# A change to a kernel

A Trainium2 kernel in raw Bass. Each change is traced through the code before it is run; then its result is given, and at the end why.

## The inputs

From the reference program:

~~~python
D_MODEL = 1024
BATCH = 1
SEQ = 256
DEPTH = 1
ATTN_HEADS = 8
ATTN_KV_GROUPS = 2
HEAD_DIM = 64
IDX_HEADS = 4
IDX_DIM = 64
TOPK_MAX = 256
Q_BLOCK = 128
NUM_BUCKETS = 32
MAX_DISTANCE = 128
HGRN_HEADS = 4
HGRN_DIM = 128
HGRN_CHUNK = 64
CONV_W = 512
CONV_K = 3
D_FF = 4 * D_MODEL
ATTN_W = ATTN_HEADS * HEAD_DIM
KV_W = ATTN_KV_GROUPS * HEAD_DIM
HGRN_W = HGRN_HEADS * HGRN_DIM
N_BRANCH = 3
EPS = 1e-6
SPLITS = (ATTN_W, KV_W, KV_W,
          IDX_HEADS * IDX_DIM, IDX_DIM, IDX_HEADS,
          HGRN_W, HGRN_W, HGRN_W, HGRN_W,
          CONV_W, CONV_W, CONV_W,
          N_BRANCH * D_MODEL)
D_IN_PROJ = sum(SPLITS)
DEPTH_2 = 2
CHUNK = 64
QBLOCK = 128
H_FOX = 8
H_CHK = 8
N_LEFT_CHUNKS = 8
BAND = (N_LEFT_CHUNKS + 1) * CHUNK
REL_CLIP = 256
N_REL = CHUNK - 1 + REL_CLIP + 1
FORGET_BIAS = 3.0
H_SB = 8
H_MLA = 8
Q_LORA = 384
KV_LORA = 256
NOPE_DIM = 64
ROPE_DIM = 32
V_DIM = 64
ROPE_THETA = 10000.0
D_FF_2 = 4 * D_MODEL
N_EVEN = (DEPTH_2 + 1) // 2
def setup_inputs(seed=0):
    out = dict(first_inputs(seed))
    for name, value in second_inputs(seed + 1).items():
        if name != "x":
            out[name + "_2"] = value
    return out
def setup_inputs(seed=0):
    import zlib
    import numpy as np
    out = dict(_drawn_inputs(seed))
    spreads = {}
    factors = {'q_norm_g': 8.0,
     'k_norm_g': 8.0,
     'hgrn_norm_g': 8.0,
     'ln_mlp_g': 3.003,
     'norm_mix_2': 2.672,
     'rel_bias_2': 4.986,
     'q_norm_2': 8.0,
     'kv_norm_2': 7.033}
    for name, (base, spread) in spreads.items():
        noise = np.random.default_rng([zlib.crc32(name.encode()), seed]).standard_normal(out[name].shape)
        drawn = base * np.exp(spread * noise) if base else spread * noise
        out[name] = __import__('jax').numpy.asarray(drawn.astype(out[name].dtype))
    for name, factor in factors.items():
        out[name] = (out[name] * factor).astype(out[name].dtype)
    return out
~~~

## The kernel

This version passes the check below. Parts that the changes do not touch are left out, as marked.

~~~python
from contextlib import ExitStack
import concourse.bass as bass
import numpy as np
from concourse import mybir
F32 = mybir.dt.float32
F32R = mybir.dt.float32r
I32 = mybir.dt.int32
ALU = mybir.AluOpType
ACT = mybir.ActivationFunctionType
AX = mybir.AxisListType
P = 128
S = 256
TT = S // P
# ... lines 14 to 27 left out
HB = 32
NHB = S // HB
# ... lines 30 to 71 left out
C_ID, C_FLIP, C_TRI, C_ONE, C_NSUF, C_NONE, C_Z, C_CM, C_Z2, C_CK, C_ST, C_BD = (P * i for i in range(12))
# ... lines 73 to 90 left out
def model(nc, stream, const, small, pos, relb, rb2, gfin, x_in, scratch, decay, out):
    with ExitStack() as ctx:
# ... lines 93 to 95 left out
        def sem(name):
            if name not in sems:
                sems[name] = ctx.enter_context(nc.semaphore(name))
            return sems[name]
# ... lines 100 to 105 left out
        Y = [sb("y_hi", [P, 2, 4, S], F32R), sb("y_lo", [P, 2, 4, S], F32R)]
# ... lines 107 to 111 left out
        posi = sb("posi", [P, TT], I32)
        arena = sb("arena", [P, ARENA])
        ps = ctx.enter_context(nc.psum_tensor("ps", [P, 8, 512], F32))
        W0, W1, W2, W3 = 4, 5, 6, 7
        at = [0]
        def area(n, start=None):
            if start is not None:
                at[0] = start
            v = arena[:, at[0]:at[0] + n]
            at[0] += n
            assert at[0] <= ARENA, at[0]
            return v
        def c3(ap, **k):
            return ap.rearrange("p (a b) -> p a b", **k)
        def cs(col, n=P):
            return cst[:, col:col + n]
        hz = c3(area(1024, 0), a=4)
        hqf = c3(area(1024), a=4)
        hin = c3(area(1024), a=TT)
        hE = area(1024)
        hW = area(1024)
        hF = area(1024)
# ... lines 134 to 140 stand in the diff
        cbT = c3(area(1024), a=4)
        hgt = c3(area(1024), a=TT)
        gate = c3(area(2048), a=TT)
        qraw = c3(area(1024), a=TT)
        kvw = c3(area(520), a=TT)
        after_kvw = at[0]
        qTd = c3(area(1024), a=4)
        kTd = area(256)
# ... lines 149 to 154 stand in the diff
        ho = c3(hF, a=TT)
        mixed = c3(arena[:, after_kvw - 520 - 1024:after_kvw - 520 + 1024], a=TT)
        o_all = c3(hqf.rearrange("p a b -> p (a b)"), a=TT)
        gates = {0: gate, 2: gate, 1: c3(att, a=TT)}
        cv_y = cbT
        t5_row = att[0:8, 0:384]
        iqk = c3(hX[:, 0:768], a=3)
        ir0 = c3(hE[:, 0:512], a=4)
        ir1 = c3(hW, a=4)
        isc = hF[:, 0:384]
        imask = hF[:, 384:768]
        Hank = gate.rearrange("p a b -> p (a b)").rearrange("p (a b) -> p a b", a=8)
        crossed = att[:, 0:1024].rearrange("p (a b c) -> p a b c", a=2, b=2)
        summed = att[:, 1024:2048].rearrange("p (a b c) -> p a b c", a=2, b=2)
# ... lines 169 to 171 left out
        fq = c3(area(1024, a2), a=4)
        fk = c3(area(1024), a=4)
        fv = c3(area(1024), a=TT)
        bq = c3(area(1024), a=4)
        bk = c3(area(1024), a=4)
        bv = c3(area(1024), a=TT)
        assert at[0] < after_kvw
# ... lines 179 to 184 left out
        cqt = c3(area(768, a2), a=TT)
        ckt = c3(area(576), a=TT)
        sq = c3(area(1024), a=4)
        sk = c3(area(1024), a=4)
        sv = c3(area(1024), a=TT)
        qtk = c3(area(1536), a=TT)
        kfl = c3(area(1536), a=TT)
        vnt = c3(area(1024), a=TT)
        rot = c3(area(64), a=TT)
        rtmp = area(512)
        sbt = c3(area(768), a=2)
        sba = [c3(bm[:].rearrange("p a b -> p (a b)")[:, 768 * p:768 * p + 768], a=2) for p in range(4)]
        sbn = c3(area(768), a=2)
        assert at[0] < after_kvw, (at[0], after_kvw)
# ... lines 199 to 204 left out
        rsB = kTd
        junk = qTd.rearrange("p a b -> p (a b)")[:, 0:512]
# ... lines 207 to 211 left out
        st20 = stat[:, 8:28]
# ... lines 213 to 222 left out
        hdT = stat[:, 200:232]
# ... lines 224 to 238 left out
        for n in JOBS:
            pair_of[n] = c % 2
            c += {"M": HALVES, "O": 2}.get(JOBS[n]["kind"], 1)
# ... lines 242 to 246 left out
        STEPS = 6
        def heads(a, n):
            h, i = divmod(n, 3)
            t = min(i, 1)
            pairs = (2 * h, 2 * h + 1) if i == 0 else (2 * h + i - 1,)
            return t, [(p, j, p + 4 * j if a == 0 else 2 * p + j) for p in pairs for j in range(2)]
        def mx_at(n):
            return (0, 4, 6, 8, 12, 14)[n]
# ... lines 255 to 261 stand in the diff
        steps_ab.update({(23, 0): [(2, -1)], (23, 1): [(2, 0)], (24, 0): [(2, 1)]})
        for n, at in enumerate(((25, 1), (26, 0), (26, 1), (27, 0), (27, 1), (28, 0))):
            steps_ab[at] = [(2, n + 2)]
        steps_cd = {(24 + (n + 1) // 2, (n + 1) % 2): [(3, n)] for n in range(-1, 8)}
        SB_SCORES = {8: 0, 11: 1, 14: 2, 17: 3}
        SB_SUMS = {u + 2: p for u, p in SB_SCORES.items()}
        MIX_LAST = last_unit(f"u{BRANCHES[2]}1")
        END_PARTS = [(0, slice(0, 512)), (0, slice(512, D)), (1, slice(0, 512)), (1, slice(512, 768)), (1, slice(768, D))]
# ... lines 270 to 275 left out
        def _(sp):
# ... lines 277 to 315 left out
            for t in range(TT):
                for half in range(2):
                    sp.wait_ge(sem("y_out"), 2 * t + half + 1)
                    c = slice(half * 512, (half + 1) * 512)
# ... lines 320 to 322 left out
        def _(pe):
# ... lines 324 to 373 left out
                m.then_inc(sem("used"), 1)
# ... lines 375 to 394 left out
                            m.then_inc(sem("used"), 1)
# ... lines 396 to 403 left out
            def tr(o, i, n=P):
                return pe.transpose(o, i, cst[0:n, C_ID:C_ID + n])
            def turn_x(i, half):
                for b in (2 * half, 2 * half + 1):
                    for t in range(TT):
                        if b == 2 * half:
                            pe.wait_ge(sem("x_ok"), 4 * (i - 1) + TT * half + t + 1)
                        for k in (2 * b, 2 * b + 1):
                            m = tr(ps[:, W0 + b, (k % 2) * S + t * P:(k % 2) * S + (t + 1) * P],
                                   x[:, t, k * P:(k + 1) * P])
                    m.then_inc(sem("n_tr"), 1)
            def turn_mixed(half):
                pe.wait_ge(sem("mixed"), 5 + half)
                for b in (2 * half, 2 * half + 1):
                    for k in (2 * b, 2 * b + 1):
                        for t in range(TT):
                            m = tr(ps[:, W0 + b, (k % 2) * S + t * P:(k % 2) * S + (t + 1) * P],
                                   mixed[:, t, k * P:(k + 1) * P])
                    m.then_inc(sem("mx_tr"), 1)
            def first_turn():
                for t in range(TT):
                    pe.wait_ge(sem("n_x"), t + 1)
                    for k in range(4):
                        m = tr(ps[:, W0 + k, t * P:(t + 1) * P], x_n[:, t, k * P:(k + 1) * P])
# ... lines 428 to 430 left out
            def second_turn():
                pe.wait_ge(sem("n_lo"), 2)
                for b in (2, 3):
                    for t in range(TT):
                        if b == 2:
                            pe.wait_ge(sem("n_x"), TT + t + 1)
                        for k in (2 * b, 2 * b + 1):
                            m = tr(ps[:, W0 + b, (k % 2) * S + t * P:(k % 2) * S + (t + 1) * P],
# ... lines 439 to 452 left out
                m.then_inc(sem("used"), 1)
            x_n = arena[:, 0:2048].rearrange("p (a b) -> p a b", a=TT)
            def att_logits(a, n, q, k):
                t, hs = heads(a, n)
                N = STEPS * a + n
# ... lines 458 to 465 left out
                m.then_inc(sem("att_qk"), 1)
            def att_turn(a, n):
                N = STEPS * a + n
# ... lines 469 to 471 left out
                for c in range(4):
                    m = tr(ps[:, W2, c * P:(c + 1) * P], Pb[:, n % 2, c * P:(c + 1) * P])
                m.then_inc(sem("att_tr"), 1)
            def att_values(a, n, v):
                t, hs = heads(a, n)
                N = STEPS * a + n
                pe.wait_ge(sem("att_ptc"), N + 1)
                if n in (0, 3) and N >= 1:
                    pe.wait_ge(sem("y_lo"), Y_DONE[a] + n // 3)
                for kt in range(t + 1):
                    for i, (p, j, h) in enumerate(hs):
                        c = i * (t + 1) + kt
                        at = p % 2 * S + t * P
                        m = pe.matmul(ps[64 * j:64 * j + 64, W3, at:at + P], v(h, kt),
                                      PTb[:, n % 2, c * P:(c + 1) * P], start=kt == 0, stop=kt == t)
                m.then_inc(sem("att_pv"), 1)
            def att_step(a, n, q, k, v):
                if n < STEPS - 1:
# ... lines 490 to 492 left out
                if 1 <= n <= STEPS:
                    att_turn(a, n - 1)
            def tok_to_feat(src):
                for b in range(2):
                    for k in (2 * b, 2 * b + 1):
                        for t in range(TT):
                            m = tr(ps[:, W0 + b, (k % 2) * S + t * P:(k % 2) * S + (t + 1) * P],
                                   src[:, t, k * P:(k + 1) * P])
# ... lines 501 to 506 left out
            pe.wait_ge(sem("id_in"), 32)
            first_turn()
            def dsa_q(h, t):
                g = slice(64 * (h // 4), 64 * (h // 4) + 64)
                return qTd[g, h % 4, t * P:(t + 1) * P]
            def dsa_k(h, w):
# ... lines 513 to 556 stand in the diff
                seq += [(name, k, h_all) for k in range(JOBS[name]["n"])]
            for nm in GATE_JOBS:
                X = h_all if nm[0] == "g" else y_of((0, 0, 1)[int(nm[1])])
                seq += [(nm, k, X) for k in range(JOBS[nm]["n"])]
            for u, (name, k, X) in enumerate(seq):
                if u in (2, 3):
                    pe.wait_ge(sem("n_lo"), u + 1)
                if name in ("u20", "u10", "u00") and k == 0:
                    pe.wait_ge(sem("y_lo"), {"u00": 2, "u20": 4, "u10": 6}[name])
# ... lines 566 to 576 left out
                if u == 11:
                    pe.wait_ge(sem("evac"), evac_no["iqk"] + 1)
                    pe.wait_ge(sem("t5_row"), 1)
                    for t in range(TT):
                        w = P * (t + 1)
                        for h in range(4):
                            g = slice(64 * (h % 2), 64 * (h % 2) + 64)
# ... lines 584 to 586 left out
                if u == 13:
                    pe.wait_ge(sem("qk_n"), 1)
                    pe.wait_ge(sem("idx_r"), 2)
                    for t in range(TT):
                        m = tr(ps[:, W0, t * P:(t + 1) * P], kvw[:, t, 0:P])
                    for j in range(4):
                        for t in range(TT):
                            m = tr(ps[:, W1 + j // 2, (j % 2) * S + t * P:(j % 2) * S + (t + 1) * P],
                                   qraw[:, t, j * P:(j + 1) * P])
                    m.then_inc(sem("qk_tr"), 1)
                if u in steps_a:
# ... lines 598 to 607 stand in the diff
            for name in ("wo0", "wo1"):
                for k in range(4):
                    if name == "wo0":
                        pe.wait_ge(sem("mx_lo"), k + 1)
                    unit(name, k, lambda kt, t: (Y8[0][:, mixed_at(kt), t * P:(t + 1) * P],
                                                    Y8[1][:, mixed_at(kt), t * P:(t + 1) * P]),
# ... lines 614 to 616 left out
            def mlp(i):
# ... lines 618 to 637 left out
                                m.then_inc(sem("used"), 1)
# ... lines 639 to 658 left out
                        m.then_inc(sem("used"), 1)
# ... lines 660 to 673 left out
                        m.then_inc(sem("used"), 1)
                        if g == NG - 1 and k == 2 and i < 2:
                            turn_x(2 * i + 2, 0)
                def down_last(u):
                    for t in range(TT):
                        for half in range(2):
# ... lines 680 to 684 left out
                            whole, left, right = slice(0, 512), slice(0, S), slice(S, 512)
                            pieces = [(ps[:, W0 + TT * half + t, :], whole, False)]
                            if half == 1 and t == 1:
                                pieces = [(ps[:, W3, left], left, False), (ps[:, 0, left], right, True)]
# ... lines 689 to 724 left out
                    m.then_inc(sem("used"), 1)
            def out_job(name, i, a, plan, first):
# ... lines 727 to 731 left out
                pe.wait_ge(sem("y_lo"), Y_DONE[a] + 1)
# ... lines 733 to 736 left out
                pe.wait_ge(sem("y_lo"), Y_DONE[a] + 2)
# ... lines 738 to 783 left out
            pe.wait_ge(sem("y_lo"), Y_DONE[1] + 2)
# ... lines 785 to 791 left out
            def sb_scores(p):
# ... lines 793 to 799 left out
                for keys, queries in ((slice(0, P), slice(0, S)), (slice(P, S), slice(P, S))):
                    at = keys.start + queries.start
# ... lines 802 to 806 left out
            def sb_sums(p):
                for j in range(2):
                    pe.wait_ge(sem("sb_nl"), 2 * p + j + 1)
                    for n in (sbn_hi, sbn_lo):
                        pe.matmul(ps[:, W0 + j, 0:3 * P], nsuf_r, n[:, j, :], start=False, stop=True,
                                  skip_group_check=True)
                for j in range(2):
                    m = pe.matmul(ps[:, W0 + j, P:S], cs(C_NONE), sbn[:, j, S:S + P], start=False, stop=True,
                                  skip_group_check=True)
                m.then_inc(sem("sb_r"), 1)
            def sb_values():
# ... lines 818 to 820 left out
                for p in range(4):
                    at = (p % 2) * S
# ... lines 823 to 885 left out
        def _(act):
            link_no = [0]
            def link(i):
                link_no[0] += 1
                i.then_inc(sem("act_link"), 1)
                act.wait_ge(sem("act_link"), link_no[0])
            def hi(u, r=0):
# ... lines 893 to 896 left out
                    act.wait_ge(sem("used"), r * 16 + (u - RING + 1))
                act.activation(whi[:, u % RING, :], raw[:, u % RAW, :], ACT.Copy).then_inc(sem("hi_done"), 1)
            def evac(name, dst, func=ACT.Copy, scale=1.0, wait=None, rows=None):
                j = JOBS[name]
                b = 2 * pair_of[name]
                act.wait_ge(sem("used"), last_unit(name) + 1)
                for s, v in wait or ():
                    act.wait_ge(sem(s), v)
                if j["kind"] == "F":
                    n = j["cols"] // P
                    src = ps[:, b:b + 2, :].rearrange("p a (b c) -> p (a b) c", b=2)[:, 0:n, :]
                else:
                    src = ps[:, b:b + 2, 0:j["cols"]]
                if name == "kn":
                    src = src.rearrange("p t (h n) -> p t h n", h=8)
                if rows is not None:
                    act.wait_ge(sem("n_rs"), rows)
                    act.activation(dst[:, 0, :], src[:, 0, :], func, scale=rs[:, 0:1])
                    act.activation(dst[:, 1, :], src[:, 1, :], func, scale=rs[:, 1:2]).then_inc(sem("evac"), 1)
                    return
                act.activation(dst, src, func, scale=scale).then_inc(sem("evac"), 1)
# ... lines 918 to 923 left out
            def squares(i, half):
                for t in range(TT):
                    c = TT * half + t
                    act.wait_ge(sem("x_ok"), 4 * (i - 1) + c + 1)
                    act.activation(junk, x[:, t, half * 512:(half + 1) * 512], ACT.Square,
                                   accum_out=ss[:, c:c + 1]).then_inc(sem("n_ss"), 1)
# ... lines 930 to 939 left out
            def att_step(a, n):
                def exps(n):
# ... lines 942 to 945 left out
                    if n >= 2:
                        act.wait_ge(sem("att_tr"), N - 1)
                    for i in range(len(hs)):
                        c = mx_at(n) + i
                        m = act.activation(Pb[:, n % 2, i * w:(i + 1) * w], Lb[:, n % 2, i * w:(i + 1) * w], ACT.Exp,
                                           bias=nmx[:, c:c + 1], accum_out=sums[:, c:c + 1])
                    m.then_inc(sem("att_exp"), 1)
                def copy(n):
                    N = STEPS * a + n
                    act.wait_ge(sem("att_tr"), N + 1)
                    if n >= 2:
                        act.wait_ge(sem("att_pv"), N - 1)
                    act.activation(PTb[:, n % 2, :], ps[:, W2, :], ACT.Copy).then_inc(sem("att_ptc"), 1)
# ... lines 959 to 962 left out
                if 0 <= n < STEPS:
                    exps(n)
            def o_hi(a, half):
                act.wait_ge(sem("att_pv"), STEPS * a + 3 * half + 3)
                act.activation(Y[0][:, Y_SLOT[a], 2 * half:2 * half + 2, :], c3(ps[:, W3, :], a=2),
                               ACT.Copy).then_inc(sem("o_hi"), 1)
            def y_hi(no, slot):
                for b in range(2):
                    act.wait_ge(sem("y_tr"), 2 * no + b + 1)
                    m = act.activation(Y[0][:, slot, 2 * b:2 * b + 2, :], ps[:, W0 + b, :], ACT.Copy,
# ... lines 973 to 975 left out
            for t in range(TT):
                act.wait_ge(sem(f"x_in{t}"), 16)
                act.activation(arena[:, 2048 + t * 512:2560 + t * 512], x[:, t, 0:512], ACT.Square,
                               accum_out=ss[:, t:t + 1]).then_inc(sem("n_ss"), 1)
# ... lines 980 to 983 left out
            def first_hi_x(k):
                act.wait_ge(sem("n_tr" if k % 2 else "f_tr"), k // 2 + 1)
                act.activation(hT[0][:, k, :], ps[:, W0 + k, 0:S], ACT.Copy,
# ... lines 987 to 996 left out
            L1 = {
                "aq": (qraw, ACT.Copy, 1.0, ()), "akv": (kvw, ACT.Copy, 1.0, ()), "iqk": (iqk, ACT.Copy, 1.0, ()),
                "hf": (hz, ACT.Copy, 1.0, ()), "hq": (hqf, ACT.Copy, 1.0, ()),
                "hi": (hin, ACT.Copy, 1.0, ()), "cc": (ccT, ACT.Copy, 1.0, ()), "ch": (chT, ACT.Copy, 1.0, ()),
                "cb": (cbT, ACT.Copy, 1.0, ()), "hg": (hgt, ACT.Copy, 1.0, ()),
# ... lines 1002 to 1007 left out
            def hi_mixed(b):
                act.wait_ge(sem("mx_tr"), b + 1)
                at = mixed_at(2 * b)
                act.activation(Y8[0][:, at:at + 2, :], ps[:, W0 + b, :], ACT.Copy).then_inc(sem("mx_hi"), 1)
            for u in range(JOBS["wo0"]["u0"]):
# ... lines 1013 to 1027 left out
                if u == 3:
                    act.wait_ge(sem("t5_ps"), 1)
                    act.activation(t5_row, ps[0:8, W0, 0:384], ACT.Copy).then_inc(sem("t5_row"), 1)
# ... lines 1031 to 1037 left out
                if u == 13:
                    act.wait_ge(sem("qk_tr"), 1)
                    act.activation(kTd, ps[:, W0, 0:S], ACT.Copy, scale=sml[:, G_K:G_K + 1])
                    act.activation(qTd, ps[:, W1:W1 + 2, :].rearrange("p a (b c) -> p (a b) c", b=2), ACT.Copy,
# ... lines 1042 to 1048 left out
                if u == E_FROM + 1:
                    act.wait_ge(sem("hg_e1"), 1)
                    link(act.activation(hE, hE, ACT.Exp))
                    act.activation(hE, hE, ACT.Ln, bias=bias1).then_inc(sem("hg_ln"), 1)
                if u == E_FROM + 7:
                    act.wait_ge(sem("hg_c"), 1)
                    link(act.activation(hz, hz, ACT.Exp, scale=-1.0))
                    act.activation(hF, hW, ACT.Exp, scale=-1.0)
                if u == E_FROM + 8:
                    link(act.activation(hdT, c3(hE, a=32)[:, :, HB - 1], ACT.Exp, scale=-1.0))
                    link(act.activation(hW, hW, ACT.Exp))
# ... lines 1060 to 1080 stand in the diff
                    link(act.activation(hE, hE, ACT.Ln, bias=bias1))
                    act.activation(hE, hE, ACT.Exp, scale=-1.0).then_inc(sem("hg_sg"), 1)
                    rsqrt(rs20[:, 0:8], nt20[:, 0:8], "hg_v", 1, "hg_r")
                if u == H_FROM + 17:
                    y_hi(0, 0)
                if u == H_FROM + 12:
                    act.wait_ge(sem("cv_y"), 1)
                    act.activation(Y[0][:, 1, :, :], cv_y, ACT.Copy).then_inc(sem("cv_hi"), 1)
# ... lines 1089 to 1096 left out
            def mlp(i):
                base = JOBS[f"mlp{i}"]["u0"]
                def up_crossed(half, u, r=0):
                    b = 2 * ((pair_of[f"mlp{i}"] + half) % 2)
                    act.wait_ge(sem("used"), r * 16 + u)
                    if half >= 2:
                        act.wait_ge(sem("m_sum"), r * 4 + (HALVES * i + half - 1))
                    act.activation(crossed[:, half % 2, :, :], ps[:, b:b + 2, S:2 * S],
                                   ACT.Copy).then_inc(sem("m_cross"), 1)
                def up_hi(half, r=0):
                    g, j = divmod(half, 2)
                    act.wait_ge(sem("m_sq"), r * 4 + (HALVES * i + half + 1))
                    if g >= 2:
                        act.wait_ge(sem("used"), r * 16 + (base + 8 * (g - 1) + 4))
                    act.activation(Y[0][:, g % 2, 2 * j:2 * j + 2, :], sqr[:, half % 2, :, :],
                                   ACT.Copy).then_inc(sem("m_hi"), 1)
# ... lines 1113 to 1148 left out
            def steps(plan, u, part):
                for a, n in plan.get((u, part), ()):
# ... lines 1151 to 1184 left out
            def sb_round(p):
                for j in range(2):
                    act.wait_ge(sem("sb_n"), 2 * p + j + 1)
                    act.activation(sbn_hi[:, j, :], sbn[:, j, :], ACT.Copy).then_inc(sem("sb_nh"), 1)
# ... lines 1189 to 1191 left out
            def sb_hi(c):
                act.wait_ge(sem("sb_v"), c + 1)
                act.activation(Y[0][:, 0, 2 * c:2 * c + 2, :], c3(ps[:, W2 + c, :], a=2), ACT.Copy).then_inc(sem("sb_hi"), 1)
            def la_squares(c):
                src = (cqt, ckt[:, :, 0:256])[c]
                act.wait_ge(sem("evac"), evac_no[("cq", "ckv")[c]] + 1)
                for t in range(TT):
                    n = src.shape[2]
                    at = 768 * c + t * n
                    m = act.activation(kfl.rearrange("p a b -> p (a b)")[:, at:at + n], src[:, t, :], ACT.Square,
                                       accum_out=st20[:, 2 * c + t:2 * c + t + 1])
                m.then_inc(sem("la_ss"), 1)
            def la_hi(c):
                act.wait_ge(sem("la_tr"), c + 1)
                for kt, (b, col) in enumerate(la_at[c]):
                    m = act.activation(latent[c][0][:, kt, :], ps[:, b, col:col + S], ACT.Copy,
                                       scale=sml[:, G_LAT[c] + kt:G_LAT[c] + kt + 1])
                m.then_inc(sem("la_hi"), 1)
            def ml_copy(c):
# ... lines 1211 to 1213 left out
                act.activation(dst[0:96, h:h + 4, :], ps[0:96, b:b + 2, :].rearrange("p a (b c) -> p (a b) c", b=2),
                               ACT.Copy, scale=scale).then_inc(sem("ml_T"), 1)
            for u in range(n3):
                if u == 2:
                    act.wait_ge(sem("c_in"), 16)
                    act.activation(unit_r, cs(C_ID), ACT.Copy)
                    act.activation(nsuf_r, cs(C_NSUF), ACT.Copy)
                    act.activation(mask_r, cs(C_ST), ACT.Copy).then_inc(sem("sb_c"), 1)
# ... lines 1222 to 1264 left out
            for t in range(TT):
                first, last = END_AT[t], END_AT[t + 1] - 1
                for i in range(first, last + 1):
                    _, c = END_PARTS[i]
                    act.wait_ge(sem("end_x"), i + 1)
                    act.activation(junk[:, 0:c.stop - c.start], x[:, t, c], ACT.Square,
                                   accum_out=end_ss[:, i:i + 1]).then_inc(sem("end_sq"), 1)
                    act.wait_ge(sem("end_sq"), i + 1)
                act.wait_ge(sem("end_v"), t + 1)
                r = rs[:, t:t + 1]
                link(act.activation(r, end_ss[:, last:last + 1], ACT.Ln, bias=nt[:, t:t + 1], scale=1.0 / D))
                act.activation(r, r, ACT.Exp, scale=-0.5).then_inc(sem("end_r"), 1)
# ... lines 1277 to 1283 stand in the diff
        @block.vector
        def _(dve):
            link_no = [0]
            def link(i):
                link_no[0] += 1
                i.then_inc(sem("dve_link"), 1)
                dve.wait_ge(sem("dve_link"), link_no[0])
# ... lines 1291 to 1327 left out
                dve.wait_ge(sem("used"), last_unit(name) + 1)
# ... lines 1329 to 1333 left out
                dve.wait_ge(sem("used"), JOBS[name]["u0"] + 2 * i + 2)
# ... lines 1335 to 1337 left out
            def keep_rsB(i):
                dve.wait_ge(sem("rsB_ps"), i)
                link(dve.tensor_copy(rsB, ps[:, W3, 0:S]))
            def att_step(a, n, bias):
                if not 0 <= n < STEPS:
                    return
                t, hs = heads(a, n)
                N = STEPS * a + n
                w = P * (t + 1)
                dve.wait_ge(sem("att_qk"), N + 1)
# ... lines 1348 to 1350 left out
                for i, (p, j, h) in enumerate(hs):
                    at = i // 2 * w
                    m = dve.tensor_tensor_reduce(Lb[:, n % 2, i * w:(i + 1) * w], ps[:, W0 + j, at:at + w],
# ... lines 1354 to 1357 left out
            def att_scale(a, n):
                N = STEPS * a + n
# ... lines 1360 to 1368 left out
            def o_lo(a, half):
                dve.wait_ge(sem("o_hi"), 2 * a + half + 1)
                kts = slice(2 * half, 2 * half + 2)
                dve.tensor_tensor(Y[1][:, Y_SLOT[a], kts, :], c3(ps[:, W3, :], a=2),
                                  Y[0][:, Y_SLOT[a], kts, :].bitcast(F32), ALU.subtract).then_inc(sem("y_lo"), 1)
            def att_slot(a, n, bias):
# ... lines 1375 to 1377 left out
                if 1 <= n <= STEPS:
                    att_scale(a, n - 1)
            def y_lo(no, slot):
                for b in range(2):
# ... lines 1382 to 1385 left out
                    m.then_inc(sem("y_lo"), 1)
# ... lines 1387 to 1449 left out
            def mix(no):
# ... lines 1451 to 1457 left out
                dve.wait_ge(sem("used"), last_unit(name) + 1)
                if no < 2:
                    dve.tensor_tensor(m, up, g, ALU.mult).then_inc(sem("mixed"), 1)
                else:
                    if no > 2:
                        dve.wait_ge(sem("mixed"), no)
                    dve.tensor_tensor(up_t, up, g, ALU.mult).then_inc(sem("up_ok"), 1)
                    dve.wait_ge(sem("up_ok"), no - 1)
                    dve.tensor_tensor(m, m, up_t, ALU.add).then_inc(sem("mixed"), 1)
            def lo_mixed(b):
                dve.wait_ge(sem("mx_hi"), b + 1)
                at = mixed_at(2 * b)
                dve.tensor_tensor(Y8[1][:, at:at + 2, :], c3(ps[:, W0 + b, :], a=2),
                                  Y8[0][:, at:at + 2, :].bitcast(F32), ALU.subtract).then_inc(sem("mx_lo"), 1)
            def turned_keys(t, n):
                return t[:, :, n - 1::-1] if n == t.shape[2] else t[:, :, 0:n][:, :, ::-1]
            c32 = c3(hE, a=32)
            for u in range(JOBS["wo0"]["u0"]):
# ... lines 1476 to 1486 left out
                if u == 7:
                    dve.wait_ge(sem("evac"), evac_no["akv"] + 1)
                    link(dve.tensor_tensor(hE, flat(qraw), flat(qraw), ALU.mult))
                    link(dve.tensor_reduce(st20[:, 0:16], c3(hE, a=16), AX.X, ALU.add))
                    e4 = hE[:, 0:256].rearrange("p (a b c) -> p a b c", a=TT, b=2)
                    k4 = kvw[:, :, 0:P].rearrange("p a (b c) -> p a b c", b=2)
                    link(dve.tensor_tensor(e4, k4, k4, ALU.mult))
                    link(dve.tensor_reduce(st20[:, 16:20], c3(hE[:, 0:256], a=4), AX.X, ALU.add))
                    dve.tensor_scalar(nt20, st20, 1.0 / 64, EPS, ALU.mult, ALU.add).then_inc(sem("qk_v"), 1)
                if u == 8:
                    dve.wait_ge(sem("qk_r"), 1)
                    refine(rs20, nt20, st20)
# ... lines 1499 to 1504 left out
                if u == 12:
                    for t in range(TT):
# ... lines 1507 to 1509 left out
                        mk = cs(C_CM) if t == 0 else cst[:, C_Z:C_Z + S]
# ... lines 1511 to 1517 left out
                if u == 21:
                    link(dve.tensor_scalar(imask, isc, -2e38, NEG, ALU.is_gt, ALU.mult))
                    dve.tensor_tensor(imask[:, 0:P], imask[:, 0:P], cs(C_CM), ALU.add)
                    link(dve.tensor_tensor(imask[:, S:S + P], imask[:, S:S + P], cs(C_CM), ALU.add))
                if u == 22:
                    dve.wait_ge(sem("hank"), 16)
                    dve.tensor_tensor(bm[:, :, 0:P], turned_keys(Hank, P),
                                      imask[:, 0:P].unsqueeze(1).to_broadcast([P, 8, P]), ALU.add)
                    dve.tensor_tensor(bm[:, :, P:3 * P], turned_keys(Hank, S),
# ... lines 1527 to 1532 stand in the diff
                    conv_tap(CONV_AT.index(u))
                if u == E_FROM + 0:
                    dve.wait_ge(sem("evac"), evac_no["hq"] + 1)
                    dve.tensor_scalar(hE, flat(hz), -1.0, 30.0, ALU.mult, ALU.min).then_inc(sem("hg_e1"), 1)
                if u == E_FROM + 2:
                    dve.wait_ge(sem("hg_ln"), 1)
                    link(dve.scalar_tensor_tensor(hW, flat(hz), -1.0, hE, ALU.mult, ALU.max))
                if u == E_FROM + 3:
                    dve.tensor_tensor(flat(hz), flat(hz), hW, ALU.add)
                if u == E_FROM + 4:
                    dve.wait_ge(sem("pl_c"), 1)
                    for hd in range(4):
                        m = dve.tensor_tensor_scan(hE[:, hd * S:(hd + 1) * S], hMask, hW[:, hd * S:(hd + 1) * S], 0.0,
                                                   ALU.mult, ALU.add)
                    link(m)
                if u == E_FROM + 5:
                    mid = c32[:, :, HB // 2 - 1:HB // 2].to_broadcast([P, 32, HB])
                    link(dve.tensor_tensor(c3(hW, a=32), c32, mid, ALU.subtract))
                    link(dve.tensor_scalar(hW, hW, 85.0, -85.0, ALU.min, ALU.max))
                if u == E_FROM + 6:
                    end = c32[:, :, HB - 1:HB].to_broadcast([P, 32, HB])
                    dve.tensor_tensor(c3(hX, a=32), end, c32, ALU.subtract).then_inc(sem("hg_c"), 1)
                if u == E_FROM + 10:
                    dve.wait_ge(sem("hg_e2"), 1)
                    dve.tensor_tensor(hF, hF, flat(hqf), ALU.mult)
                    dve.tensor_tensor(hE, hE, flat(hqf), ALU.mult)
                if u == E_FROM + 11:
                    dve.tensor_tensor(hW, hW, flat(hz), ALU.mult)
# ... lines 1561 to 1592 stand in the diff
                if u == 50:
                    mix(1)
                if u == H_FROM + 13:
                    dve.wait_ge(sem("hg_sg"), 1)
                    link(dve.tensor_tensor(hE, hE, flat(hgt), ALU.mult))
                    dve.wait_ge(sem("hg_r"), 1)
                    refine(rs20[:, 0:8], nt20[:, 0:8], st20[:, 0:8])
                if u == H_FROM + 14:
                    e8 = c3(hE, a=8)
                    link(dve.tensor_tensor(e8, e8, rs20[:, 0:8].unsqueeze(2).to_broadcast([P, 8, P]), ALU.mult))
                    dve.tensor_tensor(hF, flat(o_all), hE, ALU.mult).then_inc(sem("hg_y"), 1)
                if u == H_FROM + 17:
                    y_lo(0, 0)
# ... lines 1606 to 1616 left out
                        dve.wait_ge(sem("used"), last + 1)
# ... lines 1618 to 1638 left out
            def mlp(i):
# ... lines 1640 to 1649 left out
                def up_lo(half, r=0):
                    g, j = divmod(half, 2)
# ... lines 1652 to 1693 left out
            causal = (cs(C_CM), cst[:, C_Z:C_Z + S])
            chunked = (cs(C_CK), cst[:, C_Z2:C_Z2 + S])
# ... lines 1696 to 1698 left out
            def steps(plan, u, part):
                for a, n in plan.get((u, part), ()):
# ... lines 1701 to 1810 left out
            for u in range(n3):
# ... lines 1812 to 1829 left out
                if u in (14, 17):
# ... lines 1831 to 1833 left out
                    for t in range(TT):
                        src = cqt[:, t, :] if c == 0 else ckt[:, t, 0:256]
# ... lines 1836 to 2026 left out
~~~

## The check

Each version is built for the chip and then run in the instruction-level simulator with its race detector on. The run must end, and the outputs must be finite and agree with the reference within bounds. A version can fail by a data race, a semaphore race, a deadlock, NaN or inf, wrong values, a read of memory that it has not written, or a refusal by the build. The simulator fills memory that was never written with NaN and refuses most reads of bytes that still belong to an earlier tile.

## Change 1, to the kernel above

~~~diff
--- before.py
+++ after.py
@@ -134,7 +134,7 @@
         hX = area(1024)
         hS = c3(area(1024), a=8)
         up_t = c3(area(1024), a=TT)
-        hA = c3(area(256), a=TT)
+        hA0 = area(256)
         hMask = area(256)
         ccT = c3(area(1024), a=4)
         chT = c3(area(1024), a=4)
@@ -149,6 +149,8 @@
         att = area(2048)
         Lb = c3(att[:, 0:1024], a=2)
         Pb = c3(att[:, 1024:2048], a=2)
+        hA = [c3(v, a=TT) for v in (hA0, kTd)]
+        hS2 = [hS, c3(qTd.rearrange("p a b -> p (a b)"), a=8)]
         turned = gate.rearrange("p a b -> p (a b)")[:, 1024:2048]
         PTb = c3(turned, a=2)
         khT = c3(hz.rearrange("p a b -> p (a b)"), a=TT)
@@ -255,7 +257,9 @@
         Y_SLOT = (0, 0, 1, 1)
         Y_DONE = (0, 6, 8, 10)
         A_FROM, E_FROM, H_FROM = 26, 34, 48
-        CONV_AT = (H_FROM + 2, H_FROM + 5, H_FROM + 8, H_FROM + 11)
+        CONV_AT = (H_FROM + 2, H_FROM + 3, H_FROM + 7, H_FROM + 8)
+        steps_h = {H_FROM: ((0, 0),), H_FROM + 1: ((1, 0),), H_FROM + 5: ((2, 0), (0, 1)), H_FROM + 6: ((1, 1),),
+                   H_FROM + 10: ((2, 1),)}
         steps_a = {A_FROM + 3 * n // 2: n for n in range(8)}
         steps_a[A_FROM - 1] = -1
         steps_ab = {(14 + n, 1): [(1, n)] for n in range(-1, 8)}
@@ -513,44 +517,52 @@
                 return kTd[64 * (h // 4):64 * (h // 4) + 64, 0:w]
             def dsa_v(h, kt):
                 return kvw[:, kt, P + 64 * (h // 4):P + 64 * (h // 4) + 64]
-            def hgrn(hd, stage):
+            def hgrn(stage, g):
                 if stage == 0:
                     pe.wait_ge(sem("hg_f"), 1)
-                    for t in range(TT):
-                        c = slice(t * P, (t + 1) * P)
-                        m = pe.matmul(ps[:, W0, c], c3(hW, a=4)[:, hd, c], c3(hF, a=4)[:, hd, c],
-                                      start=True, stop=True)
+                    for i in range(2):
+                        for t in range(TT):
+                            c = slice(t * P, (t + 1) * P)
+                            m = pe.matmul(ps[:, W0, (2 * i + t) * P:(2 * i + t + 1) * P], c3(hW, a=4)[:, 2 * g + i, c],
+                                          c3(hF, a=4)[:, 2 * g + i, c], start=True, stop=True)
                     m.then_inc(sem("hg_a"), 1)
                     for t in range(TT):
-                        c = slice(t * P, (t + 1) * P)
-                        m = tr(ps[:, W1, c], c3(hX, a=4)[:, hd, c])
+                        for i in range(2):
+                            m = tr(ps[:, W1, (2 * t + i) * P:(2 * t + i + 1) * P],
+                                   c3(hX, a=4)[:, 2 * g + i, t * P:(t + 1) * P])
                     m.then_inc(sem("hg_kt"), 1)
                 elif stage == 1:
-                    if hd == 0:
+                    if g == 0:
                         pe.wait_ge(sem("evac"), evac_no["hi"] + 1)
-                    pe.wait_ge(sem("hg_ktc"), hd + 1)
-                    pe.wait_ge(sem("hg_am"), hd + 1)
-                    if hd >= 1:
-                        pe.wait_ge(sem("hg_oc"), hd)
-                    for n in range(NHB - 1):
-                        t, b = divmod(n, P // HB)
-                        r = slice(b * HB, (b + 1) * HB)
-                        m = pe.matmul(ps[:, W0 + b, S + t * P:S + (t + 1) * P], khT[r, t, hd * P:(hd + 1) * P],
-                                      hin[r, t, hd * P:(hd + 1) * P], start=True, stop=True)
+                    pe.wait_ge(sem("hg_ktc"), g + 1)
+                    pe.wait_ge(sem("hg_am"), g + 1)
+                    if g >= 1:
+                        pe.wait_ge(sem("hg_oc"), g)
+                    for i in range(2):
+                        c = slice((2 * g + i) * P, (2 * g + i + 1) * P)
+                        for n in range(NHB - 1):
+                            t, b = divmod(n, P // HB)
+                            r = slice(b * HB, (b + 1) * HB)
+                            m = pe.matmul(ps[:, W0 + b, (2 * i + t) * P:(2 * i + t + 1) * P], khT[r, t, c], hin[r, t, c],
+                                          start=True, stop=True)
                     m.then_inc(sem("hg_u"), 1)
                 else:
-                    pe.wait_ge(sem("hg_s"), 7 * hd + 4)
                     for t in range(TT):
-                        o = ps[:, W3, t * P:(t + 1) * P]
-                        m = pe.matmul(o, hA[:, t, :], hin[:, t, hd * P:(hd + 1) * P], start=True, stop=True)
-                        for b in range(P // HB):
-                            n = t * (P // HB) + b
-                            if n == 0:
-                                continue
-                            pe.wait_ge(sem("hg_s"), 7 * hd + n)
-                            m = pe.matmul(ps[b * HB:(b + 1) * HB, W3, t * P:(t + 1) * P],
-                                          c3(hE, a=4)[:, hd, n * HB:(n + 1) * HB], hS[:, n, :],
-                                          start=False, stop=True, skip_group_check=True)
+                        for i in range(2):
+                            hd = 2 * g + i
+                            if (t, i) == (0, 0):
+                                pe.wait_ge(sem("hg_s"), 14 * g + 8)
+                            c = (2 * t + i) * P
+                            m = pe.matmul(ps[:, W3, c:c + P], hA[i][:, t, :], hin[:, t, hd * P:(hd + 1) * P], start=True,
+                                          stop=True)
+                            for b in range(P // HB):
+                                n = t * (P // HB) + b
+                                if n == 0:
+                                    continue
+                                pe.wait_ge(sem("hg_s"), 14 * g + 2 * (n - 1) + i + 1)
+                                m = pe.matmul(ps[b * HB:(b + 1) * HB, W3, c:c + P],
+                                              c3(hE, a=4)[:, hd, n * HB:(n + 1) * HB], hS2[i][:, n, :],
+                                              start=False, stop=True, skip_group_check=True)
                     m.then_inc(sem("hg_o"), 1)
             seq = []
             for name in ("aq", "akv", "iqk", "hf", "hq", "hi", "cc", "ch", "cb", "hg"):
@@ -598,10 +610,10 @@
                     if u == A_FROM - 1:
                         pe.wait_ge(sem("qk_T"), 1)
                     att_step(0, steps_a[u], dsa_q, dsa_k, dsa_v)
-                if H_FROM <= u < H_FROM + 12:
-                    if u == H_FROM + 1:
-                        pe.wait_ge(sem("y_lo"), 2)
-                    hgrn((u - H_FROM) // 3, (u - H_FROM) % 3)
+                if u == H_FROM + 1:
+                    pe.wait_ge(sem("y_lo"), 2)
+                for stage, g in steps_h.get(u, ()):
+                    hgrn(stage, g)
                 if u == H_FROM + 17:
                     pe.wait_ge(sem("hg_y"), 1)
                     tok_to_feat(ho)
@@ -1060,21 +1072,17 @@
                 if u == E_FROM + 9:
                     act.activation(hE, hE, ACT.Exp, scale=-1.0)
                     act.activation(hX, hX, ACT.Exp, scale=-1.0).then_inc(sem("hg_e2"), 1)
-                if H_FROM <= u < H_FROM + 12:
-                    hd, stage = divmod(u - H_FROM, 3)
+                for stage, g in steps_h.get(u, ()):
                     if stage == 0:
-                        act.wait_ge(sem("hg_kt"), hd + 1)
-                        act.activation(khT[:, :, hd * P:(hd + 1) * P],
-                                       ps[:, W1, 0:S].rearrange("p (a b) -> p a b", a=TT),
-                                       ACT.Copy).then_inc(sem("hg_ktc"), 1)
+                        act.wait_ge(sem("hg_kt"), g + 1)
+                        act.activation(khT[:, :, g * S:(g + 1) * S], c3(ps[:, W1, :], a=TT), ACT.Copy).then_inc(sem("hg_ktc"), 1)
                     if stage == 2:
-                        act.wait_ge(sem("hg_o"), hd + 1)
-                        act.activation(o_all[:, :, hd * P:(hd + 1) * P],
-                                       ps[:, W3, 0:S].rearrange("p (a b) -> p a b", a=TT),
-                                       ACT.Copy)
-                        for t in range(TT):
-                            m = act.activation(up_t[:, t, 0:P], ps[:, W3, t * P:(t + 1) * P], ACT.Square,
-                                               accum_out=st20[:, 4 * t + hd:4 * t + hd + 1])
+                        act.wait_ge(sem("hg_o"), g + 1)
+                        act.activation(o_all[:, :, g * S:(g + 1) * S], c3(ps[:, W3, :], a=TT), ACT.Copy)
+                        for i in range(2):
+                            for t in range(TT):
+                                m = act.activation(up_t[:, t, 0:P], ps[:, W3, (2 * t + i) * P:(2 * t + i + 1) * P],
+                                                   ACT.Square, accum_out=st20[:, 4 * t + 2 * g + i:4 * t + 2 * g + i + 1])
                         m.then_inc(sem("hg_oc"), 1)
                 if u == H_FROM + 12:
                     link(act.activation(hE, hgt.rearrange("p a b -> p (a b)"), ACT.Exp, scale=-1.0))
@@ -1277,7 +1285,7 @@
         @block.gpsimd
         def _(pool):
             pool.memset(warm, 1.0).then_inc(sem("pl_w"), 1)
-            pool.memset(hA, 0.0)
+            pool.memset(hA0, 0.0)
             pool.memset(hMask, 1.0).then_inc(sem("pl_link"), 1)
             pool.wait_ge(sem("pl_link"), 1)
             pool.memset(c3(hMask, a=NHB)[:, :, 0], 0.0).then_inc(sem("pl_c"), 1)
@@ -1527,6 +1535,9 @@
                                       imask[:, P:3 * P].unsqueeze(1).to_broadcast([P, 8, S]),
                                       ALU.add).then_inc(sem("bm_ok"), 1)
                     dve.wait_ge(sem("bm_ok"), 1)
+                if u == H_FROM - 4:
+                    dve.wait_ge(sem("att_qk"), STEPS)
+                    link(dve.memset(hA[1], 0.0))
                 if u == H_FROM:
                     dve.wait_ge(sem("evac"), evac_no["cb"] + 1)
                 if u in CONV_AT:
@@ -1561,32 +1572,37 @@
                     dve.tensor_tensor(hX, hX, flat(hz), ALU.mult).then_inc(sem("hg_f"), 1)
                 if E_FROM <= u < E_FROM + 12:
                     lo(u + LEAD)
-                if H_FROM <= u < H_FROM + 12:
-                    hd, stage = divmod(u - H_FROM, 3)
+                for stage, g in steps_h.get(u, ()):
                     if stage == 0:
-                        dve.wait_ge(sem("hg_a"), hd + 1)
-                        if hd >= 1:
-                            dve.wait_ge(sem("hg_o"), hd)
-                        for t in range(TT):
-                            m = dve.copy_predicated(hA[:, t, :], cs(C_BD).bitcast(I32), ps[:, W0, t * P:(t + 1) * P])
+                        dve.wait_ge(sem("hg_a"), g + 1)
+                        if g >= 1:
+                            dve.wait_ge(sem("hg_o"), g)
+                        for i in range(2):
+                            for t in range(TT):
+                                m = dve.copy_predicated(hA[i][:, t, :], cs(C_BD).bitcast(I32),
+                                                        ps[:, W0, (2 * i + t) * P:(2 * i + t + 1) * P])
                         m.then_inc(sem("hg_am"), 1)
                     if stage == 1:
+                        dve.wait_ge(sem("hg_u"), g + 1)
                         for n in range(7):
-                            src = ps[:, W0 + n % 4, S + n // 4 * P:S + (n // 4 + 1) * P]
-                            if n == 0:
-                                dve.wait_ge(sem("hg_u"), hd + 1)
-                                m = dve.tensor_copy(hS[:, 1, :], src)
-                            else:
-                                m = dve.scalar_tensor_tensor(hS[:, n + 1, :], hS[:, n, :], hdT[:, 8 * hd + n:8 * hd + n + 1],
-                                                             src, ALU.mult, ALU.add)
-                            m.then_inc(sem("hg_s"), 1)
-                            dve.wait_ge(sem("hg_s"), 7 * hd + n + 1)
+                            for i in range(2):
+                                at = (2 * i + n // 4) * P
+                                src = ps[:, W0 + n % 4, at:at + P]
+                                v = hS2[i]
+                                if n == 0:
+                                    m = dve.tensor_copy(v[:, 1, :], src)
+                                else:
+                                    d = 8 * (2 * g + i) + n
+                                    dve.wait_ge(sem("hg_s"), 14 * g + 2 * (n - 1) + i + 1)
+                                    m = dve.scalar_tensor_tensor(v[:, n + 1, :], v[:, n, :], hdT[:, d:d + 1], src,
+                                                                 ALU.mult, ALU.add)
+                                m.then_inc(sem("hg_s"), 1)
                 if u == H_FROM + 13:
                     dve.wait_ge(sem("cv_hi"), 1)
                     dve.tensor_tensor(Y[1][:, 1, :, :], cv_y, Y[0][:, 1, :, :].bitcast(F32),
                                       ALU.subtract).then_inc(sem("y_lo"), 2)
                 if u == H_FROM + 12:
-                    dve.wait_ge(sem("hg_oc"), 4)
+                    dve.wait_ge(sem("hg_oc"), 2)
                     dve.tensor_scalar(nt20[:, 0:8], st20[:, 0:8], 1.0 / P, EPS, ALU.mult, ALU.add).then_inc(sem("hg_v"), 1)
                 if u == 48:
                     mix(0)
~~~

### Trace

1. Hunks in order.
 - Arena: `hA` becomes `hA0 = area(256)`, same size. `hA = [.. (hA0, kTd)]` and `hS2 = [hS, qTd as 8 x 128]` are new views.
 - Plan: `CONV_AT` moves to 50, 51, 55, 56. `steps_h` is 48:(0,0), 49:(1,0), 53:(2,0),(0,1), 54:(1,1), 58:(2,1).
 - PE `hgrn(stage, g)` does two heads per call. It uses banks W0 to W3 (4 to 7) in full, with `hg_a`, `hg_kt`, `hg_u`, `hg_s`, `hg_o`.
 - PE loop: the `y_lo` 2 wait is kept at 49, and the calls follow `steps_h`.
 - ACT: `khT`, `o_all` and `st20` are written per pair.
 - Pool: memset of `hA0`.
 - DVE: memset of `hA[1]` at 44, two-head masks, interleaved scan, and `hg_oc` waits for 2.

2. Shapes and counts. Stage 0, g=0 writes W0 columns (2i+t)·128 = 0, 128, 256, 384. DVE reads the same indices. Transposes fill W1 at (2t+i)·128, and `c3(ps[:, W1, :], a=TT)` reads [t, 256] into `khT[:, :, g*S:(g+1)*S]`, so token tile and head match. W3 uses (2t+i)·128 too, which matches `o_all` and the Square slices. `st20` columns 4t+2g+i are 0..7 once each. `hdT` column 8(2g+i)+n is at most 30 of 32. All close.

3. Does the scan read its own results too early? n=0 raises `hg_s` to 1 (i=0) and 2 (i=1). n=1, i=0 waits for 1; n=1, i=1 waits for 2. n=6, i=1 waits for 14g+12 and makes 14g+14. The producer of `v[:, n, :]` is increment 2(n-1)+i+1, exactly the waited number. With g=1 the base is 14 and the end is 28. The two chains are ordered.

4. Does PE overwrite U in W3? U for n=3 lies in W3 at columns 0 and 256. DVE's last read of it makes count 2·3+1+1 = 8. `pe.wait_ge(sem("hg_s"), 14 * g + 8)` precedes the first W3 write. n=4..6 sit in W0 to W2, other banks. The last PE wait, n=7, i=1, is 14g+14, so every U is consumed before stage 0 of g=1 rewrites W0 and W1.

5. Do the flags hold? Each `start=True` in W3 clears the bank's bits, as the Trainium skill's PSUM page states, but each (t, i) finishes its `start=False` additions before the next start. In stage 1, row tile b always writes bank W0+b, so no two row tiles share a bank at once; earlier full-row writes there are fenced by `hg_am`, `hg_ktc` and `hg_oc`.

6. Waits across engines. PE at 54 needs `hg_ktc` 2, `hg_am` 2 and `hg_oc` 1, all made by ACT and DVE at 53. ACT at 53 needs `hg_o` 1, from PE at 53, which needs `hg_s` 14 from DVE at 49. ACT at 58 needs `hg_o` 2, and DVE at 60 needs `hg_oc` 2. Totals reach 2, so no cycle shows.

7. `hA[1]` is `kTd`. The last logits reading `kTd` and `qTd` are n=5 at u=33, giving `att_qk` 6. `dve.wait_ge(sem("att_qk"), STEPS)` then `link(dve.memset(hA[1], 0.0))` order the reuse and initialise the tile. `hA0` is zeroed by Pool, and DVE waited `pl_c` at 38. `copy_predicated` keeps its former operand kinds. Rewriting hA for g=1 waits `hg_o` 1. Closed for kTd.

8. The taps at 50 and 51 now sit closer together. The body of `conv_tap` is left out, so whether it links internally is not shown, and nothing is rested on it.

9. Is qTd otherwise free from 49 to 58? The layout has `after_kvw = at[0]` and then `qTd = c3(area(1024))`, so qTd is arena columns after_kvw .. +1023. Yet `mixed = c3(arena[:, after_kvw - 520 - 1024:after_kvw - 520 + 1024], a=TT)` ends at after_kvw + 504. Its t=1 row starts at after_kvw - 520; columns 512..1023 of that row are after_kvw - 8 .. after_kvw + 503. So the second half of `mixed`, tile 1, covers qTd columns 0..503: slots 0, 1, 2 and most of slot 3 of `hS2[1]`.

10. When is that half written? The body naming `m` in `mix` is partly left out. `turn_mixed(half)` waits `mixed` 5+half and reads k = 4·half .. 4·half+3 of `mixed`. With six mixes, no=4 completes half 0 and no=5 completes half 1, so odd `no` is half 1. For no<2 the product goes directly into `m`, which later calls add to. `if u == 50: mix(1)` thus writes columns 512..1023 of both tiles, right between DVE's scan at 49 and PE's stage 2 at 53.

11. Following values: at 49 DVE writes `hS2[1]` slots 1..7 for head 1. At 50 `mix(1)` overwrites slots 1, 2 and 3 (384..503) with gated products. At 53 PE reads `hS2[1][:, n, :]` for n=1..3, t=0, i=1. Its `hg_s` waits are met before `mix(1)` and do not protect the slots. Whether a weight semaphore or a bank-reuse wait between 50 and 53 orders `mix(1)` before that read depends on LEAD and left-out lines; without it this is also a race.

12. The reverse direction is independent of that. At 54 DVE's stage 1 for g=1 writes slots 1..7 of `hS2[1]`, after `mix(1)` in the same queue and behind `hg_u` 2. Columns 128..503 of the overlap lose branch 0's contribution. Later `mix(3)` and `mix(5)` add onto head-3 states, and `turn_mixed(1)` feeds them to wo0. The values are finite but wrong for tokens 128..255 in output-mix columns 648..1023.

13. Weighing: the pairing logic, banks and semaphores close, while the alias of qTd with `mixed` does not. The corruption of `mixed` is certain on every schedule; a reported race between `mix(1)` and PE's state reads is possible, if unseen waits do not order them. The forecast is a failure by wrong values, with a data race as the nearest alternative.

Verdict before the run: it gives wrong values (chance of passing: 5 in 100).

### Result

The version failed with a data race.

~~~text
RaceCondition: Single-core race (core 0)
READ(arena) without proper synchronization with prior op WRITE(arena) which is DVE instruction #242, but this READ is only synchronized with DVE instructions through #229.
Prior Instruction I-7591 : DVE TensorTensor wait:S[used]>=50 out=[dt.float32@arena_set+16384:[[20744, 128], [1024, 2], [1, 512]]] in=[dt.float32@ps_set+1024:[[4096, 128], [1, 1024]], dt.float32@arena_set+14336:[[20744, 128], [1024, 2], [1, 512]]] op=AluOpType.mult  update:S[mixed]++1
Current Instruction I-1486 :  PE Matmult wait:S[hg_s]>=2 out=[dt.float32@ps_set+134784:[[4096, 32], [1, 128]]] in=[dt.float32@arena_set+17544:[[20744, 128], [1, 128]], dt.float32@arena_set+3360:[[20744, 128], [1, 32]]] start_tensor_calc=False stop_tensor_calc=True tile_size=(128, 32) tile_position=(0, 32) 
~~~

## Trying a fix

Steps 9 to 11 found this. The read at 17544 is slot 1 of `hS2[1]`; DVE #242, updating `mixed`, writes two rows from 16384, the second reaching 17919. PE is synchronised only through #229. The second states need storage outside `mixed`; `up_t` has the right size.

~~~diff
--- before.py
+++ after.py
@@ -151,5 +151,5 @@
         Pb = c3(att[:, 1024:2048], a=2)
         hA = [c3(v, a=TT) for v in (hA0, kTd)]
-        hS2 = [hS, c3(qTd.rearrange("p a b -> p (a b)"), a=8)]
+        hS2 = [hS, c3(up_t.rearrange("p a b -> p (a b)"), a=8)]
         turned = gate.rearrange("p a b -> p (a b)")[:, 1024:2048]
         PTb = c3(turned, a=2)
~~~

The states leave `mixed`. Squares dirty only slots 0 and 4 of `up_t`, after `hg_o`; the next scan follows `hg_oc` through `hg_u`. `mix(2)` needs a unit held behind `y_lo` 4, after the states' last use. No space or count changes. Risks are a left-out alias of `up_t` live at 49, and the closer convolution taps at 50, 51 and 55, 56, which may lack a wait between dependent instructions. A pass is likelier than either. Chance of passing: 80 in 100.

The patched version failed with a data race.

~~~text
RaceCondition: Single-core race (core 0)
WRITE(arena) without proper synchronization with prior op WRITE(arena) which is Activation instruction #137, but this WRITE is only synchronized with Activation instructions through #134.
Prior Instruction I-5740 : ACT Activation out=[dt.float32@arena_set+8192:[[20744, 128], [1, 128]], dt.float32@stat_set+8:[[256, 128], [1, 1]]] in=[dt.float32@ps_set+3584:[[4096, 128], [1, 128]], 0, 1, 0] func=ActivationFunctionType.Square 
Current Instruction I-5742 : ACT Activation out=[dt.float32@arena_set+8192:[[20744, 128], [1, 128]], dt.float32@stat_set+9:[[256, 128], [1, 1]]] in=[dt.float32@ps_set+3712:[[4096, 128], [1, 128]], 0, 1, 0] func=ActivationFunctionType.Square 
~~~

### A second try, on top of the first

The first fault is gone and one it hid now shows: the first try did not create it, since both writers are the change's Square loop. ACT #137 squares PSUM at 3584, that is `W3` column 0 (t=0, i=0), into arena 8192, `up_t[:, 0, 0:P]`. The current instruction squares 3712, column 128 (t=0, i=1), into the same 8192 with sums at stat+9. ACT knows its own work only through #134. The kernel formerly squared one head per `hg_o` wait; the added `for i in range(2)` writes both heads of a token tile into one scratch block with no wait between. The pair at t=1 repeats it. A repair can give the two heads disjoint scratch or put a link between them. Column block i of each row needs no semaphore.

~~~diff
--- before.py
+++ after.py
@@ -1082,5 +1082,5 @@
                         for i in range(2):
                             for t in range(TT):
-                                m = act.activation(up_t[:, t, 0:P], ps[:, W3, (2 * t + i) * P:(2 * t + i + 1) * P],
+                                m = act.activation(up_t[:, t, i * P:(i + 1) * P], ps[:, W3, (2 * t + i) * P:(2 * t + i + 1) * P],
                                                    ACT.Square, accum_out=st20[:, 4 * t + 2 * g + i:4 * t + 2 * g + i + 1])
                         m.then_inc(sem("hg_oc"), 1)
~~~

The four squares of a pair now land in slots 0, 4, 1 and 5. For g=0 PE has read those states before `hg_o`, and DVE rewrites them only after `hg_u` 2, which follows `hg_oc` 1. The g=1 squares wait for `hg_o` 2, so they follow the earlier ones too. Counts and sums stay the same. What remains open is the left-out `conv_tap` at adjacent units and later code not yet reached; a pass is likely. Chance of passing: 83 in 100.

The patched version passed the check.

The pass confirms both patches together: the states share no bytes with `mixed`, and each head of a pair squares into its own block. No semaphore, wait or overlap is given up, and the pairing stays. It also bears out that `up_t` and the closer taps raise no race, which rested on left-out lines, as did tying `mix(2)` to `y_lo` 4. The patched version was not run on a chip.

## Why change 1 failed

The deciding rule is that a semaphore count raised by a compute instruction covers the compute that its engine did before raising it, and what that engine had itself waited for, but nothing the engine does later. The `hg_s` counts that admit PE's state read come from the scan at `H_FROM + 1`, before `mix(1)`. The message shows `mix(1)` with a wait on `used`, and no printed wait holds it behind PE's read; part of the body of `mix` is left out, but the report settles that PE's read is not ordered after that write. Before the change the aliasing was harmless, since the states lived in `hS` and no printed line used `qTd` at 48..58.

The first fault can harm a chip: engines are ordered only by semaphores, as the Trainium skill's overview states. DVE's own order also puts `mix(1)` at 50 before the g=1 states at 54, which would spoil `mixed`; this was not run.

The second fault has its rule from the message: the check wants two ACT writes to the same bytes ordered by a wait, even for scratch. The earlier kernel had an `act.wait_ge(sem("hg_o"), hd + 1)` between heads, and PE raised that count only after it had waited for `hg_oc` of the head before. No printed line reads these squares, only their sums, so the order of the two writes changes no printed result.

The trace in hindsight. Steps 9 to 12 reached the first fault, down to the slots and the PE read. Step 13 went wrong in ranking: it called the race "possible" and placed wrong values above it. Step 11 rightly left the matter open to left-out lines, but the printed ones already leaned toward a race: the `hg_s` counts for the read are made at 49, and `dve.wait_ge(sem("hg_o"), g)` comes only at 53, so no printed wait holds `mix(1)` behind the read. For the opposite order PE would need a later DVE increment, and the printed `hg_s` waits of g=0 give none. The detector stops at such a pair before any output is compared.

Step 7 has a small slip that changes nothing: PE's `att_step` starts at n=-1 and guards its first part with `if n < STEPS - 1:`, so it appears to issue the logits one step ahead, and those of n=5 come with step 4 at u=32, not u=33. The count of 6 stands.

No step visited the destination `up_t[:, t, 0:P]`. Step 2 checked the source slices and the `st20` columns of the same loop, but not that i=1 writes where i=0 wrote, so its "All close" was too wide, and so was the claim of step 13 that the pairing logic and the semaphores close. The first try weighed which slots the squares dirty and missed it too; its run showed that the checker objects. The patched version separates the heads with `i * P`. The value corruption of step 12 was never seen in a run, and the patched version has no overlap to cause it.

To carry over. When a change puts new state into bytes thought to be free, sum the offsets of every view over them and list each engine's accesses during the new lifetime. If the semaphore that admits the reader was raised before an overlapping write, no other wait orders the two, and that write waits on nothing raised after the read, forecast a race ahead of wrong values. When a loop of ACT or DVE instructions gains an index, check that every destination carries it or that a wait or an explicit drain separates the writes, scratch included.
